# A change to a kernel

A Trainium2 kernel in raw Bass. Each change is traced through the code before it is run; then its result is given, and at the end why.

## The inputs

From the reference program:

~~~python
D_MODEL = 1024
BATCH = 1
SEQ = 256
DEPTH = 1
CHUNK = 64
D_MIX = D_MODEL
N_GROUPS = 4
GROUP_W = D_MIX // N_GROUPS
HEAD_DIM = 64
FOX_HEADS = GROUP_W // HEAD_DIM
FOX_DH = HEAD_DIM
Q_BLOCK = 128
FOX_BIAS_INIT = 2.0
GDN_HEADS = GROUP_W // HEAD_DIM
GDN_DK = HEAD_DIM
GDN_DV = HEAD_DIM
GDN_CONV = 4
HG_HEADS = GROUP_W // HEAD_DIM
HG_DK = HEAD_DIM
HG_DV = HEAD_DIM
HG_KW = HG_HEADS * HG_DK
GLA_HEADS = GROUP_W // HEAD_DIM
GLA_DV = HEAD_DIM
GLA_DK = HEAD_DIM // 2
GLA_KW = GLA_HEADS * GLA_DK
GLA_RANK = 16
GLA_NORM = 16.0
LA_BLOCK = 16
D_FF = ((8 * D_MODEL // 3 + 255) // 256) * 256
FFN_CONV = 3
EPS = 1e-6
IN_SIZES = (
    3 * GROUP_W, FOX_HEADS,
    3 * GROUP_W, GDN_HEADS, GDN_HEADS, GROUP_W,
    HG_KW, HG_KW, GROUP_W, GROUP_W,
    2 * GLA_KW, GROUP_W, GLA_RANK, GROUP_W,
)
IN_COLS = sum(IN_SIZES)
DEPTH_2 = 2
N_A_LAYERS = DEPTH_2 // 2
N_B_LAYERS = DEPTH_2 - N_A_LAYERS
CONV_WIDTH = 3
N_HEADS = 8
HEAD_DIM_2 = D_MODEL // (2 * N_HEADS)
def setup_inputs(seed=0):
    out = dict(first_inputs(seed))
    for name, value in second_inputs(seed + 1).items():
        if name != "x":
            out[name + "_2"] = value
    return out
def setup_inputs(seed=0):
    import zlib
    import numpy as np
    out = dict(_drawn_inputs(seed))
    spreads = {}
    factors = {'fox_b_f': 67.952, 'gla_b_gk': 3.324, 'ffn_conv_b': 2.87, 'g_pre_ple_2': 4.64}
    for name, (base, spread) in spreads.items():
        noise = np.random.default_rng([zlib.crc32(name.encode()), seed]).standard_normal(out[name].shape)
        drawn = base * np.exp(spread * noise) if base else spread * noise
        out[name] = jnp.asarray(drawn.astype(out[name].dtype))
    for name, factor in factors.items():
        out[name] = (out[name] * factor).astype(out[name].dtype)
    return out
~~~

## The kernel

This version passes the check below. Parts that the changes do not touch are left out, as marked.

~~~python
import math
from contextlib import ExitStack
import numpy as np
import concourse.bass as bass
from concourse import mybir
F = mybir.dt.float32
R = mybir.dt.float32r
I32 = mybir.dt.int32
ALU = mybir.AluOpType
ACT = mybir.ActivationFunctionType
AX = mybir.AxisListType.X
P = 128
TOK = 256
# ... lines 14 to 17 left out
RING = 3
# ... lines 19 to 24 left out
HEADS = 4
DH = 64
CHUNK = 64
GROUP = 256
# ... lines 29 to 38 left out
MIX_ORDER = ("small", "gdn_q", "gdn_k", "gdn_v", "hg_q", "fox_q", "fox_k", "fox_v", "hg_f", "gla_qk",
             "hg_i", "gla_v", "gdn_z", "hg_g", "gla_g")
BLOCK_OF = {n: i for i, n in enumerate(MIX_ORDER)}
CHANNEL_MAJOR = ("gdn_q", "gdn_k", "gdn_v", "hg_q", "gla_qk")
TOKM = {n: i for i, n in enumerate(("fox_q", "fox_k", "fox_v", "hg_f", "hg_i", "gla_v", "gdn_z", "hg_g", "gla_g"))}
# ... lines 44 to 47 left out
MASK = {n: i for i, n in enumerate(MASKS)}
# ... lines 49 to 56 left out
ROW, N_ROW = {}, 0
for _name, _n in (("fox_b_f", 4), ("gdn_dt", 4), ("gdn_a_log", 4), ("fox_on", 64),
                  ("gdn_on", 64), ("hg_on", 64), ("gla_on", 64), ("b_gk", 128), ("lambda", 256)):
    ROW[_name] = N_ROW
# ... lines 61 to 82 left out
def build(nc, weights, small_in, x_in, masks_in, ident_in, channel_in, row_in, w_gk_in, p_in, table_in,
          onehot_in, flip_in, out):
    bias_dram = nc.dram_tensor("bias_by_distance", (N_HEADS, N_DIST), F, kind="Internal").ap()
    with ExitStack() as ctx:
        sems = {}
        def sem(name):
            if name not in sems:
                sems[name] = ctx.enter_context(nc.semaphore(name))
            return sems[name]
# ... lines 92 to 101 left out
        row = sb("row", [P, N_ROW])
# ... lines 103 to 106 left out
        nlf_hi = sb("nlf_hi", [P, TT, HEADS], R)
        nlf_lo = sb("nlf_lo", [P, TT, HEADS], R)
        gd_hi = sb("gd_hi", [P, TT, HEADS], R)
        gd_lo = sb("gd_lo", [P, TT, HEADS], R)
        zeros_r = sb("zeros_r", [P, 512], R)
# ... lines 112 to 130 left out
        tokm = place([P, TT, len(TOKM), GROUP])
# ... lines 132 to 134 left out
        chm = place([P, 12, TOK])
# ... lines 136 to 181 left out
        a_top = place([P, 8, P])
        assert arena["at"] <= dec_at
        arena["at"] = dec_at
        a_la = place([P, 16, P])
        la_hi = rounded("la_hi", [P, TT, len(TOKM) * GROUP], tokm_at)[:, :, 0:3 * P]
        PS = ctx.enter_context(nc.psum_tensor("PS", [P, 8, 512], F))
# ... lines 188 to 227 left out
        r_1 = xn[:, 0, 768:1024]
# ... lines 229 to 236 left out
        def ch(name, j=0):
            return channel[:, PC[name] + j:PC[name] + j + 1]
        def rows(name, n):
            return row[:, ROW[name]:ROW[name] + n]
        def unit(v, n):
            return v.rearrange("p (u o) -> p u o", o=1).to_broadcast([P, v.shape[1], n])
        def units(v, n):
            return v.rearrange("p (o m) -> p o m", o=1).to_broadcast([P, n, v.shape[1]])
        def group_view(grp):
            return xn[:, :, grp * GROUP:(grp + 1) * GROUP]
        def u_of(t, h):
            return (h % 2) * 4 + t * 2 + h // 2
        def la_unit(t, h):
            return 8 * (h // 4) + u_of(t, h % 4)
# ... lines 251 to 254 left out
            at = (t * 2 + (h % 4) // 2) * CHUNK
            return PS[c * CHUNK:(c + 1) * CHUNK, 2 * (h // 4) + h % 2, at:at + CHUNK]
        def la_top_unit(h):
# ... lines 258 to 263 stand in the diff
        ALL_UNITS = [(t, h) for t in range(TT) for h in range(HEADS)]
        def th(v):
            return v.rearrange("p t h -> p (t h)")
        raw_loaded = [sem(f"raw_loaded{s}") for s in range(RING)]
# ... lines 268 to 278 left out
        def _(sp):
# ... lines 280 to 289 left out
            def weights_in(n):
                sp.wait_ge(lo_ready, n - RING + 1)
                sp.dma_start(raw[:, n % RING, :], weights[n - 1]).then_inc(raw_loaded[n % RING], 16)
            sp.dma_start(w_gk, w_gk_in).then_inc(sem("ident_and_channel"), 16)
            weights_in(3)
            sp.dma_start(row[:, :], row_in.partition_broadcast(P)).then_inc(sem("mix_inputs"), 16)
# ... lines 296 to 299 left out
            with sp.Fori(2, 1 + whole) as i:
                for s in range(RING):
                    sp.wait_ge(lo_ready, RING * i + (s - RING + 1))
# ... lines 303 to 312 left out
        def _(pool):
# ... lines 314 to 320 left out
            pool.memset(zeros_r[:, :].bitcast(F), 0.0).then_inc(once("zeros")[0], 1)
# ... lines 322 to 335 left out
        def _(pe):
            def mm(o, lhs, rhs, start=True, stop=True):
                return pe.matmul(o, lhs, rhs, start=start, stop=stop)
# ... lines 339 to 367 left out
            def add(o, lhs, rhs, start=False, stop=False):
                return pe.matmul(o, lhs, rhs, start=start, stop=stop, skip_group_check=True)
            def columns_by_chunk(p, n0, banks, operand):
                a_hi, a_lo = operand
                for k in range(KC):
                    for lo in range(2):
                        pe.wait_ge(lo_chunk if lo else hi_chunk, chunk_at(p, k))
                        for j, bank in enumerate(banks):
                            slot = (n0 + j) % RING
# ... lines 377 to 477 left out
                pe.wait_ge(sem("proj_bank_read0"), 1)
# ... lines 479 to 484 left out
                    last = mm(PS[:, 2, t * P:(t + 1) * P], gk_t[:, t * P:(t + 1) * P], w_gk)
                last.then_inc(sem("gk_projected"), 1)
# ... lines 487 to 496 stand in the diff
                    if MIX_ORDER[n] in CHANNEL_MAJOR:
                        at = k * 256 + f * P
                        ws_hi, ws_lo = w_hi[:, slot, at:at + P], w_lo[:, slot, at:at + P]
                        o = PS[:, bank, f * TOK:(f + 1) * TOK]
                        mm(o, ws_hi, h_hi[:, k, :], k == 0, False)
                        mm(o, ws_hi, h_lo[:, k, :], False, False)
                        last = mm(o, ws_lo, h_hi[:, k, :], False, k == KC - 1)
                    else:
                        at = slice(k * 256, (k + 1) * 256)
                        o = PS[:, bank, f * 256:(f + 1) * 256]
                        mm(o, h_hi[:, k, tok], w_hi[:, slot, at], k == 0, False)
                        mm(o, h_hi[:, k, tok], w_lo[:, slot, at], False, False)
                        last = mm(o, h_lo[:, k, tok], w_hi[:, slot, at], False, k == KC - 1)
                if f == 1:
                    last.then_inc(block_used, 1)
# ... lines 512 to 520 left out
            def gdn_channels():
                pe.wait_ge(*once("gdn_normed"))
                for s, v in enumerate((qn, kn, qi)):
                    w = v.rearrange("p (t c) d -> p t (c d)", t=TT)
                    for pair in range(2):
                        for t in range(TT):
                            last = pe.transpose(PS[:, s, pair * TOK + t * P:pair * TOK + (t + 1) * P],
                                                w[:, t, pair * P:(pair + 1) * P], ident[:, :])
                last.then_inc(sem("gdn_channel_major"), 1)
            def unit_of(v, t, h):
                return v[64 * (h % 2):64 * (h % 2) + 64, h // 2, t * P:(t + 1) * P]
            qn_t, kn_t, qi_t = chm[:, 0:2, :], chm[:, 2:4, :], chm[:, 4:6, :]
            bank2 = lambda b: PS[:, b:b + 2, :].rearrange("p b n -> p (b n)").rearrange("p (u n) -> p u n", n=P)
            def gdn_grams():
                pe.wait_ge(*once("gdn_copied"))
                for hh in range(2):
                    o = PS[:, 2 + hh, :]
                    add(o.rearrange("p (u n) -> p u n", n=P), exact("eye"), units(exact("gdn_add"), 4), start=True)
                    for part in (gd_hi, gd_lo):
# ... lines 540 to 547 stand in the diff
                    last = mm(bank2(6)[:, u_of(t, h), :], unit_of(kn_t, t, h), unit_of(qn_t, t, h))
                last.then_inc(once("qk_gram")[0], 1)
            def gdn_turn_decay():
                pe.wait_ge(*once("decay"))
                for u in range(8):
                    last = pe.transpose(bank2(2)[:, u, :], dec[:, u, :], ident[:, :])
                last.then_inc(once("decay_turned")[0], 1)
            def gdn_turn_m():
                pe.wait_ge(sem("m_ready"), 1)
                for u in range(8):
                    last = pe.transpose(bank2(0)[:, u, :], m_gd[:, u, :], ident[:, :])
                last.then_inc(once("m_turned")[0], 1)
            def gdn_cx(lv, g):
                pe.wait_ge(sem("inv_ready"), 2 * lv + g + 1)
                pe.wait_ge(sem("ct_ready"), 2 * lv + g + 1)
                for u in range(4 * g, 4 * g + 4):
                    last = mm(bank2(2)[:, u, :], c_t[:, u, :], inv[:, u, :])
                last.then_inc(sem("cx"), 1)
            def gdn_xcx(lv, g):
                pe.wait_ge(sem("cx_copied"), 2 * lv + g + 1)
                pe.wait_ge(sem("inv_t_ready"), 2 * lv + g + 1)
                for u in range(4 * g, 4 * g + 4):
                    if lv < 4:
                        mm(bank2(6)[:, u, :], inv_t[:, u, :], y_gd[:, u, :])
                    last = mm(bank2(0)[:, u, :], y_gd[:, u, :], inv_t[:, u, :])
                last.then_inc(sem("xcx"), 1)
            def gdn_solve():
                pe.wait_ge(sem("inv_t_ready"), 12)
# ... lines 576 to 581 stand in the diff
                last.then_inc(sem("solved"), 1)
            def gdn_state_in(c):
                t, half = divmod(c, 2)
# ... lines 585 to 589 left out
                for h in range(HEADS):
                    a = slice(64 * (h % 2), 64 * (h % 2) + 64)
                    bank, at = 3 * (h % 2), (h // 2) * DH
                    mm(PS[r, bank, at:at + DH], w_t[a, h // 2, tok], state[a, h // 2, :])
                    at += P * (1 + t)
                    last = mm(PS[r, bank, at:at + DH], qi_t[a, h // 2, tok], state[a, h // 2, :])
                last.then_inc(sem("w_state"), 1)
            def gdn_state_out(c):
# ... lines 598 to 600 left out
                for h in range(HEADS):
# ... lines 602 to 605 left out
                    last = mm(PS[r, 1, u * DH:(u + 1) * DH], a_qk[r, u_of(t, h), 64 * half:64 * half + 64], v_new[r, u, :])
                last.then_inc(sem("chunk_done"), 1)
            def fox_turn():
                pe.wait_ge(*once("fox_normed"))
                for s in range(2):
                    for pair in range(2):
                        for t in range(TT):
                            last = pe.transpose(PS[:, 6 + s, pair * TOK + t * P:pair * TOK + (t + 1) * P],
                                                tokm[:, t, s, pair * P:(pair + 1) * P], ident[:, :])
                last.then_inc(sem("fox_turned"), 1)
            def fox_logits(r):
                if r == 0:
                    pe.wait_ge(*once("fox_copied"))
                else:
                    pe.wait_ge(sem("fox_out_read"), r)
# ... lines 621 to 634 stand in the diff
            def fox_turn_probs(r):
                pe.wait_ge(sem("fox_probs"), 4 * (r + 1))
                for hh in range(2):
                    h = 2 * r + hh
                    pe.transpose(PS[:, 6 + hh, 2 * P:3 * P], probs0[:, h, :], ident[:, :])
                    for j in range(2):
                        last = pe.transpose(PS[:, 6 + hh, j * P:(j + 1) * P], probs1[:, h, j * P:(j + 1) * P], ident[:, :])
                last.then_inc(sem("fox_probs_turned"), 1)
            def fox_values(r):
                pe.wait_ge(sem("fox_probs_copied"), r + 1)
                for hh in range(2):
                    h = 2 * r + hh
                    v = lambda t: tokm[:, t, TOKM["fox_v"], h * DH:(h + 1) * DH]
                    o = PS[:, 6 + hh, 3 * P:512]
# ... lines 649 to 659 left out
            def la_exponents(k, part):
# ... lines 661 to 667 left out
                for t in range(TT):
                    first, second = MASK["e1"] + 2 * k, MASK["tri"] if k == 3 and t == 1 else MASK["e1"] + 2 * k + 1
# ... lines 670 to 675 left out
                last.then_inc(sem("hg_exps" if part == 0 else "gla_exps"), 1)
# ... lines 677 to 707 left out
            def la_all():
# ... lines 709 to 712 left out
                la_exponents(0, 1)
                project(BLOCK_OF["gdn_z"], 1)
                for lv in range(8):
# ... lines 716 to 725 stand in the diff
                pe.wait_ge(sem("proj_bank_read0"), BLOCK_OF["hg_i"] // 2 + 1)
                pe.wait_ge(sem("proj_bank_read1"), BLOCK_OF["gla_v"] // 2 + 1)
# ... lines 728 to 746 stand in the diff
            project(2, 0)
            turn_small()
            gk_product()
            project(2, 1)
            project(3, 0)
            gates()
            project(3, 1)
            project(4, 0)
            project(4, 1)
            gdn_tokens((0, 1), 1)
            project(5, 0)
            gdn_tokens((2,), 2)
            project(5, 1)
            project(6, 0)
            project(6, 1)
# ... lines 762 to 769 stand in the diff
                gdn_cx(lv, 0)
                gdn_cx(lv, 1)
                gdn_xcx(lv, 0)
                gdn_xcx(lv, 1)
            project(8, 1)
            gdn_solve()
            fox_turn()
            project(9, 0)
# ... lines 778 to 780 left out
            project(9, 1)
# ... lines 782 to 784 left out
            project(10, 0)
# ... lines 786 to 802 left out
                    pe.wait_ge(sem("group_normed"), 2)
# ... lines 804 to 807 left out
            def ffn(f, p):
                n0 = STEP[f"ffn{f}"]
                slot = lambda n: (n0 + n) % RING
# ... lines 811 to 814 left out
                def triple(n, at, pairs_done, odd, first=False):
                    bank = 6 if odd else 4
# ... lines 817 to 889 left out
            def turn_weights(h):
# ... lines 891 to 897 left out
                bank = h % 2 if h < 6 else h
# ... lines 899 to 956 left out
        def _(act):
            own, count = sem("act_own"), [0]
            def mark(ins):
                count[0] += 1
                ins.then_inc(own, 1)
# ... lines 962 to 964 left out
            def split(n, slot, lap, steady=True):
                act.wait_ge(raw_loaded[slot], 16 * lap)
                if steady:
                    act.wait_ge(block_used, n - (RING - 1))
                act.activation(w_hi[:, slot, :], raw[:, slot, :], ACT.Copy).then_inc(hi_ready, 1)
# ... lines 970 to 972 left out
            def prepare(p):
                hi = act_hi if PREP[p] == "kv" else h_hi
                for b in range(4):
                    if p == 0:
                        act.wait_ge(sem(f"x_loaded{b}"), 16)
                    for c in (2 * b, 2 * b + 1):
                        if p:
                            act.wait_ge(x_chunk, KC * (p - 1) + c + 1)
                        act.activation(hi[:, c, :], x[:, c, :], ACT.Identity, scale=ch(PREP[p], c)).then_inc(hi_chunk, 1)
# ... lines 982 to 1011 left out
            def mixed_hi(banks):
                for b in banks:
                    act.wait_ge(sem("mixed_turned"), b + 1)
                    act.activation(flat(act_hi[:, 2 * b:2 * b + 2, :]), PS[:, 4 + b, :], ACT.Copy).then_inc(sem("mixed_hi"), 1)
# ... lines 1016 to 1025 left out
            rstd_x(0, 6, (r_1, r_1_col))
            def block_hi(n):
                split(n, n % RING, n // RING + 1)
            def tokens_from(n):
                act.wait_ge(block_used, n + 1)
                for t in range(TT):
                    ins = act.activation(tokm[:, t, TOKM[MIX_ORDER[n]], :], PS[:, 4 + n % 2, t * GROUP:(t + 1) * GROUP],
                                         ACT.Copy, scale=r_1_col[:, 2 * t:2 * t + 1])
                ins.then_inc(sem(f"proj_bank_read{n % 2}"), 1)
            def gdn_last_tap(s, n):
                if s == 0:
# ... lines 1037 to 1043 stand in the diff
                act.wait_ge(sem("mix_inputs"), 32)
                act.wait_ge(sem("small_turned"), 1)
                act.activation(small.rearrange("p t n -> p (t n)"), PS[:, 1, 0:TT * SMALL], ACT.Copy) \
# ... lines 1047 to 1055 left out
            def gate_exps():
# ... lines 1057 to 1059 left out
                for hh in range(2):
# ... lines 1061 to 1072 left out
            def gdn_silu_qk():
                act.wait_ge(sem("gdn_taps"), 2)
                v = flat(chm[:, 0:4, :])
                act.activation(v, v, ACT.Silu).then_inc(sem("gdn_convolved"), 1)
            def silu_v_and_queries():
                act.wait_ge(sem("gdn_taps"), 3)
                v = flat(chm[:, 4:6, :])
                act.activation(v, v, ACT.Silu).then_inc(sem("gdn_convolved"), 1)
                act.wait_ge(sem("proj_bank_read0"), BLOCK_OF["hg_q"] // 2 + 1)
                v = flat(chm[:, 6:8, :])
                act.activation(v, v, ACT.Silu).then_inc(sem("queries_silu"), 1)
# ... lines 1084 to 1097 left out
            bank2 = lambda b: PS[:, b:b + 2, :].rearrange("p b n -> p (b n)")
            def gdn_grams():
                act.wait_ge(*once("decay_logs"))
                act.activation(flat(dec), bank2(2), ACT.Exp).then_inc(once("decay")[0], 1)
            def gdn_turn_decay():
                act.wait_ge(*once("decay_turned"))
                act.activation(flat(dec_t), bank2(2), ACT.Copy).then_inc(once("decay_t")[0], 1)
            def gdn_turn_m():
                act.wait_ge(*once("m_turned"))
                act.activation(flat(mt_gd), bank2(0), ACT.Copy).then_inc(once("mt_ready")[0], 1)
# ... lines 1108 to 1122 left out
                        .then_inc(sem("group_squares"), 1)
            def heads_rstd(k):
                act.wait_ge(sem("group_sums"), k + 1)
# ... lines 1126 to 1135 stand in the diff
                projected(act, "fox_k")
                act.activation(sq.rearrange("p (t s n) -> p t s n", t=TT, s=2), tokm[:, :, 0:2, :], ACT.Square) \
                    .then_inc(once("fox_squares")[0], 1)
            def fox_turn():
                act.wait_ge(sem("fox_turned"), 1)
                act.activation(flat(fq_t), PS[:, 6, :], ACT.Copy, scale=ch("fox_qn"))
                act.activation(flat(fk_t), PS[:, 7, :], ACT.Copy, scale=ch("fox_kn")).then_inc(once("fox_copied")[0], 1)
# ... lines 1143 to 1145 left out
            def fox_exps(r):
                act.wait_ge(sem("fox_max"), 2 * (r + 1))
                for hh in range(2):
                    h = 2 * r + hh
                    act.activation(probs0[:, h, :], PS[:, 6 + hh, 2 * P:3 * P], ACT.Exp, bias=stat[:, 24 + h:25 + h],
                                   accum_out=stat[:, 32 + h:33 + h]).then_inc(sem("fox_probs"), 1)
                    act.activation(probs1[:, h, :], PS[:, 6 + hh, 0:TOK], ACT.Exp, bias=stat[:, 28 + h:29 + h],
# ... lines 1153 to 1161 left out
            def la_turn_keys():
                act.wait_ge(sem("hg_keys_turned"), 1)
                act.activation(flat(chm[:, 9:11, :]), PS[:, 2, :], ACT.Copy).then_inc(sem("la_keys"), 1)
            def la_exps(k, part):
                tfn = lambda v: v.rearrange("p (f t n) -> p t f n", t=TT, n=P)
                slot = 2 * (k % 2)
                if part == 0:
# ... lines 1169 to 1171 left out
                    for j in range(2):
                        src = PS[:, 6:8, :].rearrange("p t (f l n) -> p t f l n", l=2, n=P)[:, :, :, j, :]
                        ins = act.activation(tfn(w_lv[:, slot + j, 0:512]), src, ACT.Exp)
                    ins.then_inc(sem("hg_exp"), 1)
                else:
                    act.wait_ge(sem("gla_exps"), k + 1)
                    src = PS[:, 6, :].rearrange("p (t l n) -> p l t n", l=2, n=P)
                    act.activation(w_lv[:, slot:slot + 2, 512:768].rearrange("p l (t n) -> p l t n", n=P), src, ACT.Exp) \
                        .then_inc(sem("level_exp"), 1)
            def la_diagonals():
                act.wait_ge(sem("hg_pairs_read"), 7)
                act.wait_ge(sem("gla_pairs_read"), 7)
                act.activation(a_la[0:CHUNK, :, 0:CHUNK], a_packed[0:CHUNK, :, :], ACT.Copy)
                act.activation(a_la[CHUNK:P, :, CHUNK:P], a_packed[CHUNK:P, :, :], ACT.Copy) \
                    .then_inc(sem("diagonals_spread"), 1)
# ... lines 1187 to 1200 left out
            tokens_from(BLOCK_OF["fox_q"])
            block_hi(7)
            tokens_from(BLOCK_OF["fox_k"])
            gdn_channels()
# ... lines 1205 to 1212 stand in the diff
            block_hi(10)
            for lv in range(5):
                gdn_cx(lv, 0)
                gdn_cx(lv, 1)
            gdn_solve()
            tokens_from(BLOCK_OF["hg_f"])
            fox_turn()
            projected(act, "hg_f")
            log_sigmoid(tokm[:, :, TOKM["hg_f"], :], 2)
# ... lines 1222 to 1227 left out
            tokens_from(BLOCK_OF["hg_i"])
# ... lines 1229 to 1232 left out
            tokens_from(BLOCK_OF["gla_v"])
# ... lines 1234 to 1238 left out
            tokens_from(BLOCK_OF["gdn_z"])
# ... lines 1240 to 1242 left out
            heads_rstd(0)
            tokens_from(BLOCK_OF["hg_g"])
            la_exps(2, 1)
# ... lines 1246 to 1256 stand in the diff
            mixed_hi((2, 3))
            block_hi(19)
            block_hi(20)
            prepare(1)
            def ffn(f, p):
                n0 = STEP[f"ffn{f}"]
                conv = PC[f"ffn_conv{f}"]
                def split_of(n_base, step, i):
                    split(n_base + step * i, n_base % RING, n_base // RING + 1 + step // RING * i)
                def last_tap(dst, src, q, half, ready):
                    for c in range(2):
# ... lines 1268 to 1270 left out
                        ins = act.activation(dst[:, c, :], src[:, c, :], ACT.Identity, scale=w, bias=b)
# ... lines 1272 to 1275 left out
                def up(q):
                    act.wait_ge(sem("gate_convolved"), q + (PAIRS * f + 1))
                    act.activation(s_gate, y_gate, ACT.Silu).then_inc(sem("gate_silu"), 1)
# ... lines 1279 to 1341 left out
            def ffn_and_ple(layer, p, q):
# ... lines 1343 to 1357 left out
                for part in range(5):
                    act.wait_ge(sem("ple_z"), 5 * layer + part + 1)
# ... lines 1360 to 1366 left out
            def product_squares(layer, q, part):
                act.wait_ge(sem("ple_product"), 5 * layer + part + 1)
# ... lines 1369 to 1375 left out
            for c in range(KC):
                act.activation(h_hi[:, c, :], x[:, c, :], ACT.Identity, scale=ch("pre_mix1", c)).then_inc(hi_chunk, 1)
# ... lines 1378 to 1385 left out
            def copy_weights(h):
# ... lines 1387 to 1389 left out
                bank = h % 2 if h < 6 else h
                act.activation(flat(at_wt[:, h % 4, :, :]), PS[:, bank, 0:384], ACT.Copy).then_inc(sem("att_copied"), 1)
# ... lines 1392 to 1469 left out
        def _(dve):
            own, count = sem("dve_own"), [0]
            def mark(ins):
                count[0] += 1
                ins.then_inc(own, 1)
# ... lines 1475 to 1482 left out
            tt, ts, stt = dve.tensor_tensor, dve.tensor_scalar, dve.scalar_tensor_tensor
            def split(n, slot):
                dve.wait_ge(hi_ready, n + 1)
                tt(w_lo[:, slot, :], raw[:, slot, :], w_hi[:, slot, :].bitcast(F), ALU.subtract).then_inc(lo_ready, 1)
# ... lines 1487 to 1489 left out
            pair = lambda b: PS[:, b, :].rearrange("p (c n) -> p c n", c=2)
# ... lines 1491 to 1495 left out
            def sum_of_x(p, dst):
# ... lines 1497 to 1501 left out
                tt(dst, dst, sq4[:, 3, :], ALU.add).then_inc(sem("x_sum"), 1)
            def mixed_lo(banks):
                for b in banks:
                    dve.wait_ge(sem("mixed_hi"), b + 1)
                    tt(act_lo[:, 2 * b:2 * b + 2, :], pair(4 + b), act_hi[:, 2 * b:2 * b + 2, :].bitcast(F), ALU.subtract) \
                        .then_inc(sem("mixed_split"), 1)
# ... lines 1508 to 1524 left out
            tt(small_t, PS[0:SMALL, 7, 0:TOK], r_1[0:SMALL, :], ALU.mult).then_inc(sem("proj_bank_read0"), 1)
# ... lines 1526 to 1544 left out
            def gate_parts():
# ... lines 1546 to 1549 left out
                mark(tt(nlf_lo[:, :, :], nlf, nlf_hi[:, :, :].bitcast(F), ALU.subtract))
                mark(tt(gd_lo[:, :, :], gd, gd_hi[:, :, :].bitcast(F), ALU.subtract))
                settle()
            def gk_logits():
                dve.wait_ge(sem("gk_projected"), 1)
                b = rows("b_gk", P).rearrange("p (o n) -> p o n", o=1).to_broadcast([P, TT, P])
                tt(la[:, :, 2, :], PS[:, 2, 0:256].rearrange("p (t n) -> p t n", t=TT), b, ALU.add) \
                    .then_inc(sem("gk_logits"), 1)
            def gk_logs():
# ... lines 1559 to 1561 left out
                link(stt(la[:, :, 2, :], la[:, :, 2, :], 0.0, s, ALU.min, ALU.subtract))
                mark(ts(la[:, :, 2, :], la[:, :, 2, :], 1.0 / 16.0, None, ALU.mult))
            def gate_products():
                dve.wait_ge(*once("gate_exps"))
                mark(tt(be_g, beta, e_g, ALU.mult))
# ... lines 1567 to 1573 stand in the diff
                dve.wait_ge(sem("gdn_last_tap"), s + 1)
# ... lines 1575 to 1581 stand in the diff
                dve.sem_inc(sem("gdn_taps"), 1)
# ... lines 1583 to 1589 stand in the diff
                stt(chm[:, 8, :], PS[:, 4 + n % 2, 0:TOK], 32.0 ** -0.5, r_1, ALU.mult, ALU.mult)
                tt(chm[:, 11, :], PS[:, 4 + n % 2, TOK:512], r_1, ALU.mult).then_inc(sem(f"proj_bank_read{n % 2}"), 1)
            def gdn_sums():
# ... lines 1593 to 1609 left out
            bank2 = lambda b: PS[:, b:b + 2, :].rearrange("p b n -> p (b n)").rearrange("p (u n) -> p u n", n=P)
            def gdn_grams():
                dve.wait_ge(*once("decay"))
                for t, h in ALL_UNITS:
                    u = u_of(t, h)
                    ins = stt(m_gd[:, u, :], bank2(0)[:, u, :], beta[:, t, h:h + 1], dec[:, u, :], ALU.mult, ALU.mult)
                ins.then_inc(sem("m_ready"), 1)
            def gdn_a_qk():
                dve.wait_ge(*once("decay_t"))
                dve.wait_ge(*once("qk_gram"))
                tt(a_qk, bank2(6), dec_t, ALU.mult).then_inc(sem("qk_gram_read"), 1)
            def gdn_first_inverse():
                dve.wait_ge(sem("m_ready"), 1)
                dve.wait_ge(*once("decay_turned"))
                for g in range(2):
                    mark(tt(half_units(inv, g), half_units(m_gd, g), units(mask("m1"), 4), ALU.mult))
                settle()
                for g in range(2):
# ... lines 1628 to 1637 stand in the diff
            def gdn_next_block(lv):
                for g in range(2):
                    dve.wait_ge(sem("cx"), 2 * lv + g + 1)
                    tt(half_units(c_t, g), half_units(mt_gd, g), units(mask(f"t{4 << lv}"), 4), ALU.mult) \
                        .then_inc(sem("ct_ready"), 1)
            def gdn_xcx(lv):
                for g in range(2):
                    dve.wait_ge(sem("xcx"), 2 * lv + g + 1)
                    if lv < 4:
                        tt(half_units(inv, g), half_units(inv, g), half_units(bank2(6), g), ALU.subtract) \
                            .then_inc(sem("inv_ready"), 1)
                    tt(half_units(inv_t, g), half_units(inv_t, g), half_units(bank2(0), g), ALU.subtract) \
# ... lines 1650 to 1675 left out
            def fox_and_gdn_norm():
# ... lines 1677 to 1681 left out
                mark(tt(v, v, rows("fox_on", DH).rearrange("p (a b d) -> p a b d", a=1, b=1).to_broadcast([P, TT, HEADS, DH]),
                        ALU.mult))
                settle()
            def gdn_gate():
                mark(tt(group_view(1), group_view(1), tokm[:, :, 6, :], ALU.mult))
                signal(sem("group_normed"), 1)
            def la_norm():
                dve.wait_ge(sem("group_rstd"), 2)
                for b in range(2):
                    src = PS[:, 6 + b, :].rearrange("p (t h d) -> p t h d", t=TT, d=DH)
                    s = stat[:, 8 + 8 * b:16 + 8 * b].rearrange("p (t h o) -> p t h o", t=TT, o=1).to_broadcast([P, TT, HEADS, DH])
                    mark(tt(by_head(group_view(2 + b)), src, s, ALU.mult))
                settle()
                v = xn[:, :, 2 * GROUP:4 * GROUP]
                mark(tt(v, v, tokm[:, :, 7:9, :].rearrange("p t g n -> p t (g n)"), ALU.mult))
                signal(sem("group_normed"), 1)
            def scale_queries():
# ... lines 1699 to 1710 stand in the diff
                mark(dve.tensor_copy(group_view(1), PS[:, 1, :].rearrange("p (t n) -> p t n", t=TT)))
                settle()
                for t in range(TT):
                    for hh in range(2):
                        v = group_view(1)[:, t, :].rearrange("p (h d) -> p h d", d=DH)[:, hh:hh + 3:2, :]
                        at = P * (1 + t)
                        ins = tt(v, v, PS[:, 3 * hh, at:at + P].rearrange("p (h d) -> p h d", d=DH), ALU.add)
# ... lines 1718 to 1762 left out
            def la_all():
# ... lines 1764 to 1782 left out
                def select(lv):
                    for hg in (True, False):
# ... lines 1785 to 1795 left out
                        else:
                            ins = dve.tensor_copy(a_top[:, 4:8, :].rearrange("p (b u) n -> p b (u n)", b=2),
# ... lines 1798 to 1803 left out
                for lv in range(8):
# ... lines 1805 to 1807 left out
                    if lv in (0, 2, 4):
                        block_lo(14 + lv // 2)
                    if lv == 1:
# ... lines 1811 to 1818 stand in the diff
            gdn_scale(0, 1)
            block_lo(3)
# ... lines 1821 to 1827 left out
            block_lo(4)
# ... lines 1829 to 1831 left out
            block_lo(5)
            gdn_taps(2, 3)
            hg_queries()
            gdn_sums()
# ... lines 1836 to 1847 stand in the diff
                gdn_xcx(lv)
                if lv == 1:
                    fox_scale()
                if lv == 3:
                    block_lo(9)
# ... lines 1853 to 1856 left out
            block_lo(10)
# ... lines 1858 to 1861 left out
            block_lo(11)
# ... lines 1863 to 1870 left out
            block_lo(12)
            fox_out(1)
            dve.sem_inc(sem("group_out"), 1)
# ... lines 1874 to 1881 stand in the diff
            mixed_lo((2, 3))
            block_lo(19)
# ... lines 1884 to 1909 left out
            def add_post(u, q, y, banks_first=False, between=None):
                scaled, done = sem("y_scaled"), [T_PARTS * q]
                dve.wait_ge(sem("y_rstd"), q + 1)
                def scale(b, half=None):
                    if half is None:
                        tt(y_scaled[b], y(b), units(r_y, 2), ALU.mult).then_inc(scaled, 1)
# ... lines 1916 to 1972 left out
            def ffn(f, p):
# ... lines 1974 to 1977 left out
                def read(z, bank, done, q, n_used):
                    dve.wait_ge(block_used, n_used)
                    tt(z, pair(bank), units(r_x[:, 0:TOK], 2), ALU.mult).then_inc(done, 1)
# ... lines 1981 to 1995 left out
                def triple(q, n_base, step, i, odd):
                    bank = 6 if odd else 4
                    split_of(n_base + 2, step, i)
                    read(z_gate, bank, sem("gate_read"), q, n_base + 1 + step * i)
                    gate(q)
                    split_of(n_base + 3, step, i)
                    read(z_up, bank + 1, sem("up_read"), q, n_base + 2 + step * i)
# ... lines 2003 to 2039 left out
            for i in range(4):
# ... lines 2041 to 2046 left out
                tt(s_gate, pair(sc_banks[i][0]), units(r_x2, 2), ALU.mult).then_inc(sem("sc_gc"), 1)
                dve.wait_ge(sem("sc_gc"), i + 1)
                dve.wait_ge(block_used, n + 2)
                tt(y_up, s_gate, pair(sc_banks[i][1]), ALU.mult).then_inc(sem("sc_product"), 1)
# ... lines 2051 to 2068 left out
            def ffn_and_ple(layer, p, q):
# ... lines 2070 to 2078 left out
                row = p + 1
# ... lines 2080 to 2087 left out
                def product(b, half=None):
                    dve.wait_ge(sem("gate_sigmoid"), 5 * layer + (b + 1 if half is None else b + half + 1))
# ... lines 2090 to 2123 left out
            def keys(j):
                idx = ATT_ORDER.index(("k", j))
                dve.wait_ge(block_used, a0 + idx + 1)
                tt(k_t[:, 2 * j:2 * j + 2, :], pair(ATT_BANK[idx]), units(r_x[:, 0:TOK], 2), ALU.mult).then_inc(sem("kq_read"), 1)
# ... lines 2128 to 2247 left out
        for part in (1, 2, 0):
# ... lines 2249 to 2278 left out
    for lv in range(6):
# ... lines 2280 to 2282 left out
    for lv in range(6):
# ... lines 2284 to 2287 left out
    for lv in range(7):
# ... lines 2289 to 2293 left out
    add = {"fox_add": c <= r, "gdn_add": same & (c <= r)}
    rows = [np.where(add[n], 0.0, NEG) if n in add else one[n] + np.zeros((P, P)) for n in MASKS]
    return np.stack(rows, axis=1).astype(np.float32)
def distance_one_hot():
    dist = 255 - np.arange(N_DIST)
    n, exact, far = 32, 16, 128
# ... lines 2300 to 2303 left out
def kernel(**inputs):
# ... lines 2305 to 2307 left out
    row = np.concatenate([a["fox_b_f"][0], a["gdn_dt_bias"][0], a["gdn_a_log"][0],
# ... lines 2309 to 2324 left out
~~~

## The check

Each version is built for the chip and then run in the instruction-level simulator with its race detector on. The run must end, and the outputs must be finite and agree with the reference within bounds. A version can fail by a data race, a semaphore race, a deadlock, NaN or inf, wrong values, a read of memory that it has not written, or a refusal by the build. The simulator fills memory that was never written with NaN and refuses most reads of bytes that still belong to an earlier tile.

## Change 1, to the kernel above

~~~diff
--- before.py
+++ after.py
@@ -258,6 +258,8 @@
             return 4 * (h // 4) + (h % 2) * 2 + (h % 4) // 2
         def half_units(v, g):
             return v[:, 4 * g:4 * g + 4, :]
+        def bank_of_block(n):
+            return {3: 7, 4: 6}.get(n, 4 + n % 2)
         def projected(engine, what):
             n = BLOCK_OF[what]
             engine.wait_ge(sem(f"proj_bank_read{n % 2}"), n // 2 + 1)
@@ -487,10 +489,10 @@
             def exact(name):
                 return level_masks[:, MASK[name], :]
             def project(n, f):
-                slot, bank = n % RING, 4 + n % 2
+                slot, bank = n % RING, bank_of_block(n)
                 if f == 0:
                     block_ready(n)
-                    if n > 2:
+                    if n > 4:
                         pe.wait_ge(sem(f"proj_bank_read{n % 2}"), n // 2)
                 tok = slice(f * P, (f + 1) * P)
                 for k in range(KC):
@@ -540,8 +542,9 @@
                         g = part[:, :, hh:hh + 3:2].rearrange("p t (h o) -> p t h o", o=1).to_broadcast([P, TT, 2, P])
                         add(o.rearrange("p (t h n) -> p t h n", t=TT, n=P), exact("blk_tri"), g)
                 for t, h in ALL_UNITS:
+                    mm(bank2(0)[:, u_of(t, h), :], unit_of(kn_t, t, h), unit_of(kn_t, t, h))
+                for t, h in ALL_UNITS:
                     u = u_of(t, h)
-                    mm(bank2(0)[:, u, :], unit_of(kn_t, t, h), unit_of(kn_t, t, h))
                     last = add(bank2(2)[:, u, :], ngd[:, t, h:h + 1].to_broadcast([P, P]), mask("blk_tri"))
                 last.then_inc(once("decay_logs")[0], 1)
                 for t, h in ALL_UNITS:
@@ -576,6 +579,8 @@
                 for t, h in ALL_UNITS:
                     m, u = u_of(t, h), t * HEADS + h
                     mm(PS[:, 2, u * DH:(u + 1) * DH], inv_t[:, m, :], vb[:, u, :])
+                for t, h in ALL_UNITS:
+                    m, u = u_of(t, h), t * HEADS + h
                     a = 64 * (h % 2)
                     at = (h // 2) * TOK + t * P
                     last = mm(PS[a:a + 64, 3, at:at + P], kbg[:, u, :], inv_t[:, m, :])
@@ -621,14 +626,15 @@
                 tri3 = level_masks[:, MASK["tri"]:MASK["tri"] + 3, :].rearrange("p a n -> p (a n)")
                 for hh in range(2):
                     h = 2 * r + hh
+                    o = PS[:, 6 + hh, 0:3 * P]
+                    for part in (nlf_hi, nlf_lo):
+                        add(o, part[:, 0, h:h + 1].to_broadcast([P, P]), tri3, start=part is nlf_hi)
+                        add(o[:, P:TOK], part[:, 1, h:h + 1].to_broadcast([P, P]), exact("tri"))
+                    add(o[:, P:3 * P].rearrange("p (u n) -> p u n", n=P), exact("eye"), units(exact("fox_add"), 2))
+                for hh in range(2):
                     a = slice(64 * hh, 64 * hh + 64)
                     q, k = fq_t[a, r, :], fk_t[a, r, :]
                     o = PS[:, 6 + hh, 0:3 * P]
-                    add(o, zeros_r[:, 0:P], zeros_r[:, 0:3 * P], start=True)
-                    add(o[:, P:3 * P].rearrange("p (u n) -> p u n", n=P), exact("eye"), units(exact("fox_add"), 2))
-                    for part in (nlf_hi, nlf_lo):
-                        add(o, part[:, 0, h:h + 1].to_broadcast([P, P]), tri3)
-                        add(o[:, P:TOK], part[:, 1, h:h + 1].to_broadcast([P, P]), exact("tri"))
                     add(o[:, 0:TOK], q[:, P:TOK], k)
                     last = add(o[:, TOK:3 * P], q[:, 0:P], k[:, 0:P])
                 last.then_inc(sem("fox_logits"), 1)
@@ -716,10 +722,10 @@
                     if lv < 6:
                         la_exponents(lv // 2 + 1, lv % 2)
                     la_pairs(lv)
-                    if lv in (0, 1):
-                        project(BLOCK_OF["hg_g"], lv)
-                    if lv in (3, 4):
-                        project(BLOCK_OF["gla_g"], lv - 3)
+                    if lv in (0, 2):
+                        project(BLOCK_OF["hg_g"], lv // 2)
+                    if lv in (5, 6):
+                        project(BLOCK_OF["gla_g"], lv - 5)
             def la_out():
                 src = lambda h, t: tokm[:, t, TOKM["hg_i"] if h < 4 else TOKM["gla_v"], (h % 4) * DH:(h % 4 + 1) * DH]
                 o = lambda h, t: PS[:, 6 + h // 4, t * 256 + (h % 4) * DH:t * 256 + (h % 4 + 1) * DH]
@@ -728,19 +734,15 @@
                 pe.wait_ge(sem("hg_pairs_read"), 8)
                 pe.wait_ge(sem("gla_pairs_read"), 8)
                 pe.wait_ge(sem("diagonals_spread"), 1)
-                for bank in (6, 7):
-                    pe.matmul(PS[:, bank, :], zeros_r[:, 0:P], zeros_r[:, :], start=True, stop=False, skip_group_check=True)
                 for h in range(8):
                     for t in range(TT):
-                        pe.matmul(o(h, t), a_la[:, la_unit(t, h), :], src(h, t), start=False, stop=False,
-                                  skip_group_check=True)
+                        add(o(h, t), a_la[:, la_unit(t, h), :], src(h, t), h % 4 == 0 and t == 0)
                 pe.wait_ge(sem("group_normed"), 1)
                 turn_mixed((0, 1))
                 for h in range(8):
                     if h % 4 == 0:
                         pe.wait_ge(sem("hg_pairs_read" if h == 0 else "gla_pairs_read"), 9)
-                    last = pe.matmul(o(h, 1), a_top[:, la_top_unit(h), :], src(h, 0), start=False, stop=True,
-                                     skip_group_check=True)
+                    last = add(o(h, 1), a_top[:, la_top_unit(h), :], src(h, 0), False, True)
                 last.then_inc(sem("la_out"), 1)
             first_columns()
             mean_of_x(0, 6, sum_1, True)
@@ -762,8 +764,8 @@
             gdn_channels()
             project(7, 0)
             gdn_grams()
+            gdn_turn_decay()
             project(7, 1)
-            gdn_turn_decay()
             gdn_turn_m()
             project(8, 0)
             for lv in range(5):
@@ -1037,7 +1039,7 @@
                     act.wait_ge(sem("ident_and_channel"), 48)
                 act.wait_ge(sem("gdn_scaled"), s + 1)
                 for f in range(2):
-                    ins = act.activation(chm[:, 2 * s + f, :], PS[:, 4 + n % 2, f * TOK:(f + 1) * TOK], ACT.Identity,
+                    ins = act.activation(chm[:, 2 * s + f, :], PS[:, bank_of_block(n), f * TOK:(f + 1) * TOK], ACT.Identity,
                                          scale=ch("gdn_conv", 3 * 6 + 2 * s + f))
                 ins.then_inc(sem("gdn_last_tap"), 1)
             def gates():
@@ -1126,10 +1128,11 @@
                 s = stat[:, 8:24]
                 link(act.activation(s, s, ACT.Ln, scale=1.0 / DH, bias=eps[:, :]))
                 act.activation(s, s, ACT.Exp, scale=-0.5).then_inc(sem("group_rstd"), 1)
-            def silu_gates():
-                projected(act, "hg_g")
-                projected(act, "gla_g")
-                act.activation(tokm[:, :, 6:9, :], tokm[:, :, 6:9, :], ACT.Silu).then_inc(sem("gates_silu"), 1)
+            def silu_gates(first, n):
+                for what in ("gdn_z", "hg_g", "gla_g")[first:first + n]:
+                    projected(act, what)
+                v = tokm[:, :, 6 + first:6 + first + n, :]
+                act.activation(v, v, ACT.Silu).then_inc(sem("gates_silu"), 1)
                 act.preload_act_table_set(TABLES)
             def fox_squares():
                 projected(act, "fox_q")
@@ -1205,8 +1208,8 @@
             block_hi(8)
             fox_squares()
             gdn_grams()
+            gdn_turn_decay()
             tokens_from(BLOCK_OF["fox_v"])
-            gdn_turn_decay()
             gdn_turn_m()
             rstd16("fox_sums", "fox_rstd", 1.0 / DH)
             block_hi(9)
@@ -1246,11 +1249,12 @@
             block_hi(16)
             la_exps(3, 0)
             la_exps(3, 1)
+            silu_gates(0, 2)
+            la_diagonals()
             tokens_from(BLOCK_OF["gla_g"])
-            silu_gates()
-            la_diagonals()
+            mixed_hi((0, 1))
+            silu_gates(2, 1)
             block_hi(17)
-            mixed_hi((0, 1))
             heads_squares(1)
             heads_rstd(1)
             block_hi(18)
@@ -1567,7 +1571,7 @@
                 signal(sem("gk_read"), 1)
             def gdn_scale(s, n):
                 dve.wait_ge(block_used, n + 1)
-                tt(pair(4 + n % 2), pair(4 + n % 2), units(r_1, 2), ALU.mult).then_inc(sem("gdn_scaled"), 1)
+                tt(pair(bank_of_block(n)), pair(bank_of_block(n)), units(r_1, 2), ALU.mult).then_inc(sem("gdn_scaled"), 1)
             def gdn_taps(s, n):
                 if s == 0:
                     dve.wait_ge(sem("ident_and_channel"), 48)
@@ -1575,7 +1579,7 @@
                 for d in range(1, 4):
                     for f in range(2):
                         dst = chm[:, 2 * s + f, d:TOK]
-                        mark(stt(dst, PS[:, 4 + n % 2, f * TOK:(f + 1) * TOK - d], ch("gdn_conv", (3 - d) * 6 + 2 * s + f),
+                        mark(stt(dst, PS[:, bank_of_block(n), f * TOK:(f + 1) * TOK - d], ch("gdn_conv", (3 - d) * 6 + 2 * s + f),
                                  dst, ALU.mult, ALU.add))
                     settle()
                 signal(sem(f"proj_bank_read{n % 2}"), 1)
@@ -1583,7 +1587,7 @@
             def hg_queries():
                 n = BLOCK_OF["hg_q"]
                 dve.wait_ge(block_used, n + 1)
-                tt(chm[:, 6:8, :], pair(4 + n % 2), units(r_1, 2), ALU.mult).then_inc(sem(f"proj_bank_read{n % 2}"), 1)
+                tt(chm[:, 6:8, :], pair(bank_of_block(n)), units(r_1, 2), ALU.mult).then_inc(sem(f"proj_bank_read{n % 2}"), 1)
             def gla_queries_and_keys():
                 n = BLOCK_OF["gla_qk"]
                 dve.wait_ge(block_used, n + 1)
@@ -1628,10 +1632,12 @@
                     tt(half_units(inv, g), units(ident[:, :], 4), half_units(inv, g), ALU.subtract) \
                         .then_inc(sem("inv_ready"), 1)
             def gdn_first_turned():
-                dve.wait_ge(sem("qk_gram_read"), 1)
                 dve.wait_ge(*once("mt_ready"))
                 for g in range(2):
                     tt(half_units(c_t, g), half_units(mt_gd, g), units(mask("t2"), 4), ALU.mult).then_inc(sem("ct_ready"), 1)
+                gdn_a_qk()
+                dve.wait_ge(sem("qk_gram_read"), 1)
+                for g in range(2):
                     link(tt(half_units(inv_t, g), half_units(mt_gd, g), units(mask("t1"), 4), ALU.mult))
                     tt(half_units(inv_t, g), units(ident[:, :], 4), half_units(inv_t, g), ALU.subtract) \
                         .then_inc(sem("inv_t_ready"), 1)
@@ -1699,12 +1705,12 @@
                 dve.wait_ge(sem("queries_silu"), 1)
                 mark(ts(chm[:, 6:8, :], chm[:, 6:8, :], DH ** -0.5, None, ALU.mult))
                 settle()
-            def gate_gains():
-                dve.wait_ge(sem("gates_silu"), 1)
-                gains = row[:, ROW["gdn_on"]:ROW["gdn_on"] + 3 * DH].rearrange("p (g o d) -> p g o d", g=3, o=1)
+            def gate_gains(first, n):
+                dve.wait_ge(sem("gates_silu"), 1 if first == 0 else 2)
+                gains = row[:, ROW["gdn_on"] + first * DH:ROW["gdn_on"] + (first + n) * DH].rearrange("p (g o d) -> p g o d", g=n, o=1)
                 for t in range(TT):
-                    v = tokm[:, t, 6:9, :].rearrange("p g (h d) -> p g h d", d=DH)
-                    mark(tt(v, v, gains.to_broadcast([P, 3, HEADS, DH]), ALU.mult))
+                    v = tokm[:, t, 6 + first:6 + first + n, :].rearrange("p g (h d) -> p g h d", d=DH)
+                    mark(tt(v, v, gains.to_broadcast([P, n, HEADS, DH]), ALU.mult))
                 settle()
             def gdn_out():
                 dve.wait_ge(sem("chunk_done"), 4)
@@ -1811,8 +1817,8 @@
                         heads_sums(0)
                     if lv == 3:
                         fox_and_gdn_norm()
-                    if lv == 6:
-                        gate_gains()
+                    if lv == 5:
+                        gate_gains(0, 2)
                         gdn_gate()
             def block_lo(n):
                 split(n, n % RING)
@@ -1836,12 +1842,11 @@
             block_lo(6)
             gdn_norms()
             block_lo(7)
+            block_lo(8)
             gdn_grams()
-            block_lo(8)
             gdn_first_inverse()
-            gdn_a_qk()
+            gdn_first_turned()
             fox_sums()
-            gdn_first_turned()
             for lv in range(5):
                 if lv < 4:
                     gdn_next_block(lv)
@@ -1874,8 +1879,9 @@
             la_clear()
             block_lo(13)
             la_all()
+            mixed_lo((0, 1))
+            gate_gains(2, 1)
             block_lo(17)
-            mixed_lo((0, 1))
             heads_sums(1)
             la_norm()
             block_lo(18)
~~~

### Trace

1. The hunks in order.
 - `bank_of_block`: block 3 goes to bank 7, block 4 to bank 6, the others stay at 4 + n%2.
 - `project`: that bank, and the read wait only for n > 4.
 - PE `gdn_grams` and `gdn_solve`: matmuls regrouped by bank (0/1, then 2/3; 2, then 3).
 - `fox_logits`: zero matmul dropped, start on the `nlf_hi` matmul, q·k last, banks 6/7.
 - PE `la_all`: hg_g at lv 0 and 2, gla_g at lv 5 and 6.
 - `la_out`: zero matmuls dropped, start on h%4==0, t==0.
 - PE and ACT `gdn_turn_decay` moved earlier.
 - ACT: `silu_gates(first, n)` split; `la_diagonals` moved before `tokens_from(gla_g)`, and `mixed_hi((0,1))` before the last silu.
 - DVE: bank names; `gdn_first_turned` absorbs `gdn_a_qk`; `gate_gains` split and `gdn_gate` moved to lv 5; `block_lo(8)` earlier; `mixed_lo((0,1))` earlier.

2. Block 3 in bank 7 with no wait. The earlier occupant is the small block, read by `tt(small_t, PS[0:SMALL, 7, 0:TOK], ...)`, which increments `proj_bank_read0` to 1. PE executes `pe.wait_ge(sem("proj_bank_read0"), 1)` in the code before the gk product, ahead of `project(3, 0)`. Ordered.

3. Block 4 in bank 6. The earlier printed use is `rstd_x(0, 6, (r_1, r_1_col))` on ACT. `small_t` uses `r_1`, so its increment follows that value. The column part is ahead of ACT's later copy of `small`, but the PE body of `gates()` is left out, and so are the banks it writes.

4. Counts of the bank semaphores. read1: block 1 gives 1, block 3 gives 2, block 5 gives 3. Block 5 in bank 5 waits read1 ≥ 2, which covers block 1. Block 6 in bank 4 waits read0 ≥ 3 (small, block 2, block 4), which covers block 2. Block 7 waits read1 ≥ 3, its true predecessor. ACT's increment for block 5 needs `block_used` 6, hence `project(5)`, hence read1 ≥ 2, so DVE and ACT increments cannot mix. Readers `gdn_scale`, `gdn_taps`, `gdn_last_tap` and `hg_queries` all use `bank_of_block`. The next printed writer of banks 6/7, the q·k gram, waits `gdn_copied`, downstream of `gdn_normed`, which DVE raises after `gdn_taps(2, 3)` and `hg_queries()`.

5. Regrouped grams. `unit_of` takes rows 64*(h%2), and `u_of` puts odd h in units 4-7. So the two row tiles now run next to each other, row 0 into bank 0 and row 64 into bank 1. The Trainium skill's PSUM page forbids different row tiles in one bank; these differ. `gdn_solve`'s second loop uses column tiles a=0/64 of bank 3 with full rows, which that page permits. The increments stay on the last matmul.

6. `fox_logits`. For hh=0 the `nlf_hi` matmul with start covers columns 0:384 of bank 6, so every bit there is cleared and set with data overwritten. Then 128:256, `nlf_lo`, eye on 128:384, and q·k on 0:256 and 256:384 all add. hh=1 starts bank 7 in between, which leaves bank 6's bits alone. The q·k row tiles 0 and 64 are in banks 6 and 7. The sum is unchanged.

7. `la_out` starts. h=0,t=0 clears bank 6 and writes 0:64; h=0,t=1 at 256:320 finds clear bits and overwrites; h=3,t=1 fills the last columns. h=4 does the same in bank 7. The `a_top` matmuls then add where bits are set. Correct.

8. Earlier `gdn_turn_decay`. PE waits `decay`, raised by ACT's `gdn_grams` after `decay_logs`. ACT then waits `decay_turned`, and only afterwards `tokens_from(7)` needs `project(7, 1)`. PE has no wait on ACT's later step, so there is no cycle. `block_lo(8)` needs `hi_ready` 9 from `block_hi(8)`, ahead of ACT's `gdn_grams`. Closed.

9. `gdn_first_turned`. `c_t` is now written before `gdn_a_qk` reads `dec_t`, while `inv_t` still follows `qk_gram_read`. Does `c_t` share bytes with `dec_t`? The placement is left out; nothing printed shows that it does. `gdn_xcx` writes banks 6/7 after `inv_t_ready`, which follows the `a_qk` read.

10. `la_all` order. hg_g (block 13, bank 5) finishes at PE lv 2; ACT reads it before `la_exps(2, 1)`, whose exponents PE issues at lv 3. DVE at lv 5 waits `gates_silu` 1; ACT raises it after `la_exps(3, 1)`, fed by PE's lv 5 exponents, which precede `la_pairs(5)`. No cycle shows. `silu_gates(0, 2)` waits read0 ≥ 7 and read1 ≥ 7, both already given. Gains for g=2 and g=1 match slots 6:8 and 8:9, and the second half precedes `la_norm`.

11. Who protects bank 4 after gla_g? Block 14 lies in bank 4 + 14%2 = 4. ACT reads it in `tokens_from(BLOCK_OF["gla_g"])` and raises `proj_bank_read0` to 8. `mixed_hi((0,1))` reads `PS[:, 4 + b, :]` for b=0,1, so `turn_mixed((0, 1))` on PE writes banks 4 and 5. PE's waits before it:
 - `proj_bank_read0` ≥ 10//2+1 = 6 and `proj_bank_read1` ≥ 11//2+1 = 6;
 - both pairs reads ≥ 8;
 - `diagonals_spread` ≥ 1;
 - `group_normed` ≥ 1.

12. Before the change, `la_diagonals` followed `tokens_from(gla_g)` and `silu_gates` on ACT, so `diagonals_spread` covered the read. `group_normed` covered it too, as `gate_gains` waited for a silu over all three gates. Now `diagonals_spread` is raised before `tokens_from(gla_g)`. `group_normed` 1 comes from `gdn_gate` at lv 5, after `gates_silu` 1, which waits only for gdn_z and hg_g. The pairs reads come from DVE, whose printed waits up to that point never touch the gla_g read; `gates_silu` 2 is awaited only after `mixed_lo((0, 1))`. Value 8 of `proj_bank_read0` is awaited by no printed PE line.

13. Can queue order help? ACT is in order, but PE's `turn_mixed` is on another engine. The 16 `a_la` matmuls between `diagonals_spread` and the transposes give time, not order. A transposed write into bank 4 can meet ACT's read of the same bank and quadrant; the PSUM page names that a collision, with wrong read data. The body of `turn_mixed` is left out; a wait in it would be the only thing to order the pair. The other printed waits for that step (`group_normed` 1 and 2) stand outside it.

14. Remaining: `mixed_lo` waits `mixed_hi`, raised by ACT before the last silu, and `block_hi(17)` needs `block_used` 15, given at lv 6. No cycle.

15. Weighing. Most of the change closes: starts, row tiles, counts and order. What stays open is ACT's read of gla_g in bank 4 against PE's transposes for the mixed groups, as both former indirect orderings were removed. The alias of `c_t` is only a question. The forecast is a data race on bank 4, with some doubt from the unprinted body of `turn_mixed`.

Verdict before the run: it fails with a data race (chance of passing: 40 in 100).

### Result

The version failed with a data race.

~~~text
PsumBankConflict: PSUM bank conflict (core 0): PE WRITE(PS) and the earlier Activation READ(PS) both use PSUM bank 4, partitions 0-31, and nothing orders them: the earlier instruction is Activation instruction #133 and engine PE is only synchronized with Activation instructions through #131.
Prior Instruction I-6968 : ACT Activation out=[dt.float32@arena_set+8064:[[24312, 128], [1, 256]]] in=[dt.float32@PS_set+2304:[[4096, 128], [1, 256]], 0, dt.float32@xn_set+1794:[[2048, 128], [1, 1]], 0] func=ActivationFunctionType.Copy  update:S[proj_bank_read0]++1
Current Instruction I-1668 :  PE Matmult wait:S[group_normed]>=1 out=[dt.float32@PS_set+2048:[[4096, 128], [1, 128]]] in=[dt.float32@ident_set:[[128, 128], [1, 128]], dt.float32@xn_set:[[2048, 128], [1, 128]]] start_tensor_calc=True stop_tensor_calc=True is_transpose=True tile_size=(128, 128) tile_position=(0, 0) 
~~~

## Trying a fix

Steps 11 and 12 found this. The earlier Activation READ is `tokens_from(BLOCK_OF["gla_g"])`, raising `proj_bank_read0` to 8; PE's transpose in `turn_mixed((0, 1))` waits only `group_normed` ≥ 1. PE must await that eighth read, leaving the earlier `la_diagonals` in place.

~~~diff
--- before.py
+++ after.py
@@ -739,4 +739,5 @@
                         add(o(h, t), a_la[:, la_unit(t, h), :], src(h, t), h % 4 == 0 and t == 0)
                 pe.wait_ge(sem("group_normed"), 1)
+                pe.wait_ge(sem("proj_bank_read0"), BLOCK_OF["gla_g"] // 2 + 1)
                 turn_mixed((0, 1))
                 for h in range(8):
~~~

The count is 14 // 2 + 1 = 8, one increment for each even block, raised with the last gla_g read. That read needs `block_used` 15, given at PE's lv 6, and `la_diagonals`, whose waits of 7 precede PE's own waits of 8, so no cycle closes. Bank 5 is covered because `gates_silu` 1 follows the hg_g read. A later fault after the first transposes could still have been hidden, but the printed order there closes. Chance of passing: 90 in 100.

The patched version passed the check.

The run confirms that a wait for the eighth `proj_bank_read0` increment orders the pair; the patched version was not run on a chip. The patch cures the fault; PE's transposes, and the PE instructions after them, now wait for that read, and the rest of the change stays. Moving `tokens_from(BLOCK_OF["gla_g"])` before `la_diagonals()` would also mend it, at the cost of the earlier signal. "waits only `group_normed` ≥ 1" holds for that instruction; `la_out` has five more waits before it.

## Why change 1 failed

Before the change two chains protected bank 4: `diagonals_spread` came after the gla_g read on ACT, and `group_normed` came after a silu that waited for all three gates. The change cut both.

The rule comes from the message and from the PSUM page of the Trainium skill: a TensorE write and a ScalarE read at once on one bank and quadrant raise `PSUM_COLLISION`, with wrong read data. A chip would be harmed whenever the two overlap.

The trace in hindsight. The forecast was right. Steps 11 and 12 decided it, and they hold: the transposes write bank 4, and each wait that step 11 lists can be met before the gla_g read. The result settles the doubt of step 13: no wait in the unprinted `turn_mixed` orders the pair. The patched version keeps the `c_t` order of step 9 and the early bank 6 use of step 3, so neither fails this check. Steps 3, 9 and 13 rested on left-out lines. Step 11 inferred banks 4 and 5 for the transposes from `mixed_hi`; the message confirms bank 4.

To carry over. When a signal is moved ahead of a PSUM read, or a combined wait is split, list each later access by another engine to that bank and quadrant, reads included, and check that a wait ahead of it is still met only after the read.
